# A change to a kernel

A Trainium2 kernel in raw Bass. Each change is traced through the code before it is run; then its result is given, and at the end why.

## The inputs

From the reference program:

~~~python
D_MODEL = 1024
BATCH = 1
SEQ = 256
DEPTH = 1
HEAD_DIM = 64
ATTN_GROUPS = ((128, 1), (512, 4), (2048, 16))
N_GROUPS = len(ATTN_GROUPS)
ATTN_HEADS_PER_GROUP = 4
ATTN_GROUP_WIDTH = ATTN_HEADS_PER_GROUP * HEAD_DIM
Q_BLOCK = 128
ROPE_THETA = 10000.0
RWKV_HEADS = 8
RWKV_WIDTH = RWKV_HEADS * HEAD_DIM
DECAY_LORA = 32
ICLR_LORA = 32
GATE_LORA = 96
RWKV_GN_EPS = 64e-5
D_FF = 4 * D_MODEL
PLE_DIM = 256
NORM_EPS = 1e-6
ATTN_QKV_COLS = 3 * N_GROUPS * ATTN_GROUP_WIDTH
RWKV_SPLITS = (RWKV_WIDTH, 2 * RWKV_WIDTH, 3 * RWKV_WIDTH,
               3 * RWKV_WIDTH + DECAY_LORA, 3 * RWKV_WIDTH + DECAY_LORA + ICLR_LORA)
RWKV_COLS = 3 * RWKV_WIDTH + DECAY_LORA + ICLR_LORA + GATE_LORA
GATE_COLS = 2 * D_MODEL
IN_COLS = ATTN_QKV_COLS + RWKV_COLS + GATE_COLS
SB_HEADS = 4
DSA_HEADS = 4
NSA_HEADS = 4
BRANCH_WIDTH = 4 * HEAD_DIM
IDX_HEADS = 4
IDX_DIM = 64
DSA_TOPK = 256
CMP_LEN = 32
CMP_STRIDE = 16
CMP_HIDDEN = 128
SEL_LEN = 64
SEL_TOPN = 16
WINDOW = 512
def setup_inputs(seed=0):
    out = dict(first_inputs(seed))
    for name, value in second_inputs(seed + 1).items():
        if name != "x":
            out[name + "_2"] = value
    return out
def setup_inputs(seed=0):
    import zlib
    import numpy as np
    out = dict(_drawn_inputs(seed))
    spreads = {}
    factors = {'rwkv_k_k': 6.16,
     'rwkv_k_a': 3.393,
     'rwkv_ln_w': 3.925,
     'rwkv_ln_b': 4.059,
     'mix_post_norm': 3.843,
     'ffn_pre_norm': 4.05,
     'ffn_post_norm': 4.598,
     'ple_post_norm': 4.829,
     'norm_mix_2': 3.307,
     'cmp_pos_k_2': 8.0,
     'cmp_w1_k_2': 3.588,
     'cmp_w2_k_2': 3.198,
     'cmp_pos_v_2': 6.583,
     'norm_mem_q_2': 8.0,
     'norm_mem_kv_2': 8.0,
     'norm_ffn_2': 2.813}
    for name, (base, spread) in spreads.items():
        noise = np.random.default_rng([zlib.crc32(name.encode()), seed]).standard_normal(out[name].shape)
        drawn = base * np.exp(spread * noise) if base else spread * noise
        out[name] = __import__('jax').numpy.asarray(drawn.astype(out[name].dtype))
    for name, factor in factors.items():
        out[name] = (out[name] * factor).astype(out[name].dtype)
    return out
~~~

## The kernel

This version passes the check below. Parts that the changes do not touch are left out, as marked.

~~~python
from contextlib import ExitStack
import itertools
import math
import numpy as np
import concourse.bass as bass
from concourse import mybir
F32 = mybir.dt.float32
F32R = mybir.dt.float32r
I32 = mybir.dt.int32
ALU = mybir.AluOpType
ACT = mybir.ActivationFunctionType
AX = mybir.AxisListType.X
NEG = -1e30
TAKEN = -3e38
EPS = 1e-6
# ... lines 16 to 97 left out
    def up(self, *name, by=1):
        self.n += by
        assert self.value.setdefault(name, self.n) == self.n, (self.handle, name)
        return self.handle
    def land(self, *name):
        return self.up(*name, by=16)
    def at(self, *name):
        assert self.value[name] if Count.known else True, name
        return self, self.value.get(name, 0)
# ... lines 107 to 110 left out
    def wait_ge(self, count, value):
        if self.past.get(count, 0) < value:
            self.past[count] = value
            self.e.wait_ge(count.handle, value)
class Blank:
    def then_inc(self, sem, by=1):
        return self
    def wait_ge(self, sem, value):
        return self
# ... lines 120 to 141 left out
    def beside(self, main, side, lag):
        more = self.go("side", side)
        n = 0
        while self.go("main", main):
            n += 1
            if n > lag and more:
                more = self.go("side", side)
        while more:
            more = self.go("side", side)
# ... lines 151 to 206 left out
def program(nc, A, consts, vecs, pt, out):
    with ExitStack() as ctx:
# ... lines 209 to 213 left out
        PSUM = ctx.enter_context(nc.psum_tensor("psum", [128, 8, 512], F32))
        OR, OC = 0, 6 * 2048
# ... lines 216 to 218 left out
        OPE = OU + 2048
        P = OPE + 2048
# ... lines 221 to 226 left out
        for n, (off, size) in enumerate(PARTS):
            with ExitStack() as st:
                if off:
                    st.enter_context(nc.sbuf_tensor(f"before{n}", [128, off], F32))
# ... lines 231 to 235 left out
        def view(off, n):
            for x, a, b in ((low, 0, P), (mid_, P, P + 11776), (high, P + 11776, P + 31264)):
                if a <= off and off + n <= b:
                    return x[:, off - a:off - a + n]
            assert False, (off, n)
        def view3(off, a, b):
            return view(off, a * b).rearrange("p (a b) -> p a b", a=a)
        def rview(off, n):
            size, a, x = min((size, a, m) for m, (x, (a, size)) in enumerate(zip(parts_mem, PARTS)) if a <= off and off + n <= a + size)
            return parts_mem[x][:, off - a:off - a + n]
# ... lines 246 to 258 left out
        def half_of(x, i, n):
            return x[:, i, 512 * n:512 * n + 512]
# ... lines 261 to 266 left out
        norm_ss = {(tag, i): small(6) for tag in ("x", "ff", "pg", "in2", "mq", "mk", "fn", "fi") for i in range(2)}
# ... lines 268 to 277 left out
        pE = view3(OPE, 2, 1024)
# ... lines 279 to 323 left out
        H = view3(P + 7168, 2, 1024)
        XN = view3(P + 9216, 2, 1024)
        xr = view3(P + 23552, 2, 1024)
        o_d = out[0].rearrange("(i p) d -> p i d", p=128)
        x_d = A["x"][0].rearrange("(i p) d -> p i d", p=128)
        gain = {"ff": view(P, 1024), "pg": view(P + 1024, 1024), "in2": view(P + 2048, 1024), "fi": view(P + 28672, 1024)}
        half_rows = [slice(0, 64), slice(64, 128)]
        hid1 = view3(P + 11776, 32, 256)
# ... lines 332 to 337 stand in the diff
        def rope_to(n):
            return RC[:, 6:10:3, :] if n == 5 else RC[:, 10:11, :] if n == 6 else RC[:, 2 * (n - 2):2 * (n - 2) + 2, :]
# ... lines 340 to 368 left out
        mq = view3(P + 17920, 2, 256)
# ... lines 370 to 374 left out
        def slot_at(n):
            return OPE if n == 6 else P + 28200 if n == 7 else OR + 2048 * n
# ... lines 377 to 423 left out
        ST = {"st1": Stream("st1", w_in, slots_1, [s for _, s in slots_1], rview3(OR + 2048 * 3, 8, 256), ulr,
# ... lines 425 to 431 left out
        HEAD = {"ff": (2, plan_f), "in2": (3, plan_2), "fn": (2, plan_n)}
        DOWN = {"dn1": (A["w_ff_out"][0], hid1, 32, P + 3072, P + 19968), "dn2": (A["w_ffn_out_2"][0], hid2, 22, P + 3072, P + 17408)}
        WO = {"wo1": (A["w_out"][0], [P + 15360 + 2048 * n for n in range(4)], mHi, mLo),
# ... lines 435 to 443 left out
        gain_in = {k: count("gain_" + k) for k in ("ff", "pg", "in2", "fi")}
        slot_in = [count(f"slot_in{n}") for n in range(8)]
        ple_pe, ple_act = count("ple_pe"), count("ple_act")
        seam_pe, seam_act, seam_dve, seam_pool = [count("seam_" + n) for n in ("pe", "act", "dve", "pool")]
# ... lines 448 to 455 left out
        wo_pe, wo_act, wo_dve = [count("wo_" + n) for n in ("pe", "act", "dve")]
        down_pe, down_act, down_dve = [count("down_" + n) for n in ("pe", "act", "dve")]
# ... lines 458 to 462 left out
        mem_pe, mem_act, mem_dve = [count("mem_" + n) for n in ("pe", "act", "dve")]
# ... lines 464 to 469 left out
        def held(*name):
            return SLOT.get(name, 0)
        def up_wl(tag, k):
            return rview(slot_at(held(tag, k // 2)), 2048)[:, 1024 * (k % 2):1024 * (k % 2) + 1024]
        def sync_program(e):
            q = Waits(e)
            tenant = [()] * 8
            def cols(W, c0, w, k0, nk, d0, width):
                src = W[128 * k0:128 * (k0 + nk), c0:c0 + w].rearrange("(k p) n -> p k n", p=128)
                return lambda n: (slot3(n, nk, width)[:, :, d0:d0 + w], src)
            def load(name, n, pieces, *until):
                for event in tenant[n]:
                    q.wait_ge(*event)
                for j, piece in enumerate(pieces):
                    o, src = piece(n)
                    e.dma_start(o, src).then_inc(slot_in[n].land(*name, *([j] if j + 1 < len(pieces) else [])), 16)
                tenant[n] = until
                SLOT[name] = n
            def stream(tag, turn):
                st = ST[tag]
                for j, (pieces, _) in enumerate(st.slots):
                    load((tag, j), turn[j % 3], [cols(*p) for p in pieces], main_pe.at(tag, j, 1))
            def head(tag, W, slots):
                for n, s in enumerate(slots):
                    load((tag, "head", n), s, [cols(W, c0, w, 0, 8, d0, 256) for c0, w, d0 in HEAD[tag][1][n][0]], head_pe.at(tag, n))
# ... lines 495 to 501 stand in the diff
                    load((tag, n), ring[(at + n) % 6], [cols(W, 0, 1024, 2 * n, 2, 0, 1024)], down_pe.at(tag, 1, 2 * n + 1))
            for n in range(2):
                _, src = cols(A["w_ple"][0], 512 * n, 512, 0, 2, 512 * n, 1024)(0)
# ... lines 505 to 513 left out
            e.dma_start(xr, x_d).then_inc(xr_in.land("xr"), 16)
            q.wait_ge(*up_dve.at("m", 1, 1))
            for tag, name in (("ff", "mix_post_norm"), ("pg", "ffn_post_norm"), ("in2", "ple_post_norm")):
                e.dma_start(gain[tag], A[name].rearrange("a n -> (a n)").partition_broadcast(128)).then_inc(gain_in[tag].land("gain"), 16)
# ... lines 518 to 525 left out
            tenant[6] = (seam_dve.at("in2", 1, "pt", 1), seam_act.at("in2", 1, "ps", 1))
            def up2(b, n):
                load((b, 0), n, [cols(A["w_up_2"][0, b], 0, 1024, 0, 2, 0, 1024)], up_pe.at(b, 1, 1))
# ... lines 529 to 535 stand in the diff
                                        A[name][0][1024 * s:1024 * s + 1024, :].rearrange("(l d) n -> d l n", d=64)).then_inc(w1_in.land(h, s), 16)
                    for o, name in ((0, "cmp_w2_k_2"), (64, "cmp_w2_k_2"), (128, "cmp_w2_v_2"), (192, "cmp_w2_v_2")):
                        e.dma_start(cw2[:, o:o + 64], A[name][0]).then_inc(cw2_in.land(o), 16)
# ... lines 539 to 547 left out
            squares("wo2", (5, 1, 4), 1)
            w_kv = A["w_mem_kv_2"][0]
            load(("mem_k",), 2, [cols(w_kv, 0, 256, 0, 8, 0, 256)], mem_pe.at("k"))
            load(("mem_q",), 3, [cols(A["w_mem_q_2"][0], 0, 256, 0, 8, 0, 256)], mem_pe.at("q"))
# ... lines 552 to 558 stand in the diff
            for j, (pieces, _) in enumerate(ST["fn"].slots):
                load(("fn", j), ring[(2 + j) % 6], [cols(A["w_ffn_in_2"][0], *p[1:]) for p in pieces], main_pe.at("fn", j, 1))
            down("dn2", ring, 22)
            q.wait_ge(*seam_dve.at("fi", 0, "y"))
            e.dma_start(o_d[:, 0, :], XN[:, 0, :]).then_inc(out_done.land(0), 16)
            q.wait_ge(*seam_dve.at("fi", 1, "y"))
            e.dma_start(o_d[:, 1, 512:1024], half_of(XN, 1, 1)).then_inc(out_done.land(1, 1), 16)
            q.wait_ge(*out_done.at(1, 0))
        def tensor_program(e, turns):
            q = Waits(e)
            free = {b: () for b in range(8)}
            pa, pg = itertools.cycle((2, 3, 4)), itertools.cycle((0, 1))
            def bank(b):
                for event in free[b]:
                    q.wait_ge(*event)
                return PSUM[:, b, :]
# ... lines 575 to 602 left out
            def seam(tag, i, at_once=False):
                yield
                if at_once:
                    for _ in turn(tag, i, XN):
                        pass
                    yield
                    yield
                else:
                    yield from turn(tag, i, XN)
# ... lines 612 to 617 left out
            def head(tag, banks, freed, late):
                slots, plan = HEAD[tag]
# ... lines 620 to 639 left out
            def feature_chunk(st, j, b, widths, freed, late):
                p = bank(b)
                hi, lo_ = st.hi3(j), rslot3(held(st.tag, j), *st.shape(j)[0:2])
# ... lines 643 to 666 left out
            def wide_chunk(st, j, b, freed):
                hi, lo_ = st.hi3(j), rslot3(held(st.tag, j), *st.shape(j)[0:2])
# ... lines 669 to 687 left out
            def token_range(st, j0, n, w, freed, late):
                nk = 8 // n
                banks = [next(pg), next(pg)]
                for s in range(n):
                    j = j0 + s
                    hi, lo_ = st.hi3(j), rslot3(held(st.tag, j), *st.shape(j)[0:2])
                    for i in range(2):
# ... lines 695 to 705 left out
                                if (s, i, kk) == (0, 0, 1):
                                    late()
                                yield
# ... lines 709 to 717 stand in the diff
                        k, c = 4 * (n // 2) + kk, slice(512 * kk, 512 * kk + 512)
                        q.wait_ge(*wo_dve.at(tag, "lo", n, kk // 2))
                        q.wait_ge(*wo_act.at(tag, "th", i, k // 4))
                        l = WO[tag][2][:, k, 128 * i:128 * i + 128]
                        mm(PSUM[:, banks[n % 2], :], l, hi[:, c], k == 0, False)
# ... lines 723 to 742 stand in the diff
                base = o + 1280 * (k % 3) if k < K - 8 else o_tail + 1280 * (k - K + 8)
                wh, ah = rview(base, 1024), rview(base + 1024, 256)
                wl = rview(OR + 2048 * held(tag, k // 2) + 1024 * (k % 2), 1024)
                al = rview(P + 11776 + 256 * k, 256)
# ... lines 747 to 754 left out
            def down_part(tag, i, k):
                down_half(tag, i, k, 0)
                down_half(tag, i, k, 1).then_inc(down_pe.up(tag, i, k), 1)
# ... lines 758 to 762 left out
                        down_part(tag, 1, k)
            def down_second(tag, read):
# ... lines 765 to 771 stand in the diff
                        yield
            def down_columns(tag):
# ... lines 774 to 778 left out
                t.then_inc(down_pe.up(tag, 1, "half"), 1)
                for k in range(K - 8, K):
                    down_half(tag, 1, k, 1).then_inc(down_pe.up(tag, 1, k), 1)
                    if k % 4 == 3:
                        yield
            def nothing(*_):
                pass
            q.wait_ge(*pt_in.at("pt"))
# ... lines 787 to 815 left out
            def gate(r, late):
                yield from token_range(st1, GATE_AT[r], 2, 512, lambda i: [main_act.at("g1", r, i)], late)
# ... lines 818 to 821 left out
            def rwkv():
                def product(name, h, l, r, freed):
                    b = next(rw_bank)
                    p = bank(b)
                    for j in range(2):
                        t = mm(p[:, 256 * j:256 * j + 256], l(2 * h + j), r(2 * h + j), True, True)
                    t.then_inc(rw_pe.up(name, h), 1)
                    free[b] = [freed]
# ... lines 830 to 1215 left out
            def ff_in(tag):
                yield from head(tag, (0, 1, 2), lambda n: [main_dve.at(tag, n)], nothing)
                n = HEAD[tag][0]
                for j in range(len(ST[tag].slots)):
                    if ST[tag].wide(j):
                        yield from wide_chunk(ST[tag], j, 4 + 2 * (j % 2), [main_dve.at(tag, n + j, "x")])
                    else:
                        yield from feature_chunk(ST[tag], j, (n + j) % 4, [128, 128], [main_dve.at(tag, n + j)], nothing)
            def seam_gate(i):
                yield
# ... lines 1226 to 1232 stand in the diff
            def rotate2(n):
                if n >= 2:
                    m = 1 if n == 6 else 2
# ... lines 1236 to 1438 left out
            def two_norms():
                rows = seam("mq", 0)
# ... lines 1441 to 1452 left out
            def product(name, b, rhs, event, freed):
# ... lines 1454 to 1471 left out
            pm = [itertools.cycle((2, 3, 4)), itertools.cycle((5, 6, 7))]
# ... lines 1473 to 1524 left out
            def mem_out(i, banks):
# ... lines 1526 to 1533 left out
                t.then_inc(mem_pe.up("y", i), 1)
# ... lines 1535 to 1541 left out
        def scalar_program(e, turns):
            q = Waits(e)
            pa, pg = itertools.cycle((2, 3, 4)), itertools.cycle((0, 1))
            def bank(b):
                return PSUM[:, b, :]
            def act(o, a, f, bias=0.0, scale=1.0, accum=None):
                if accum is None:
                    return e.activation(o, a, f, bias=bias, scale=scale)
                return e.activation(o, a, f, bias=bias, scale=scale, accum_out=accum)
            def copy(o, a):
                return e.activation(o, a, ACT.Copy)
            def square(tag, i, src, dst):
                act(dst, src, ACT.Square, accum=norm_ss[tag, i][:, 3:4]).then_inc(seam_act.up(tag, i, "ns"), 1)
            def halves_square(tag, i, made):
                for n in range(2):
# ... lines 1557 to 1565 stand in the diff
                    q.wait_ge(*wo_pe.at(tag, "t", i, b))
                    act(WO[tag][2][:, 4 * b:4 * b + 4, 128 * i:128 * i + 128], quarters(bank(n)), ACT.Identity,
                        scale=1.0 if tag == "pg" else 0.5).then_inc(wo_act.up(tag, "th", i, b), 1)
                    yield
            def split(st, j, parts=(0, 1)):
# ... lines 1571 to 1573 left out
                whole, hi = slot3(held(st.tag, j), nk, width), st.hi3(j)
# ... lines 1575 to 1577 left out
                for h in parts:
                    r = slice(nk // 2 * h, nk // 2 * (h + 1))
                    copy(hi[:, r, 0:w], whole[:, r, 0:w]).then_inc(split_act.up(st.tag, j, h), 1)
            def split_u(st, i):
                a = slice(128 * i, 128 * i + 128)
                for b in range(2):
                    q.wait_ge(*seam_dve.at(head_of[st.tag], i, b))
                copy(st.uh[:, :, a], uT[:, :, a]).then_inc(split_act.up(st.tag, "u", i), 1)
            head_of = {"st1": "x", "ff": "ff", "st2": "in2", "fn": "fn"}
            def head(tag, st, read):
                slots, plan = HEAD[tag]
                apart = st.both is not None
# ... lines 1590 to 1627 left out
            def split_wo(tag, n, *events):
                whole, hi = slot(held(tag, n)), rview(WO[tag][1][n], 2048)
                q.wait_ge(*landed(tag, n))
                for event in events:
                    q.wait_ge(*event)
                for h in range(2):
                    c = slice(1024 * h, 1024 * h + 1024)
                    copy(hi[:, c], whole[:, c]).then_inc(wo_act.up(tag, "hi", n, h), 1)
# ... lines 1636 to 1705 left out
            def gate(r):
                def read(i, p):
                    if r < 2:
                        q.wait_ge(*rw_pe.at("X21"))
                    act(gates_sb[:, i, 512 * r:512 * r + 512], p, ACT.Tanh, scale=0.5).then_inc(main_act.up("g1", r, i), 1)
                yield from token_range(st1, GATE_AT[r], 2, read)
# ... lines 1712 to 1928 left out
            turns.alone(turn_parts("wo1", 0))
            for n in (2, 3):
                split_wo("wo1", n, *over)
# ... lines 1932 to 1942 stand in the diff
            first_rows = block()
# ... lines 1944 to 1950 stand in the diff
                act(rl[n % 2], halves(bank(b)), ACT.Relu).then_inc(main_act.up("ff", n), 1)
            def swiglu(n, b):
                if n >= 2:
                    q.wait_ge(*main_dve.at("fn", n - 2))
                act(sl[n % 2], bank(b)[:, 0:256], ACT.Sigmoid).then_inc(main_act.up("fn", n), 1)
# ... lines 1956 to 1959 left out
            def swiglu_wide(n, b):
                low_sum("fn", n, b)
                q.wait_ge(*main_dve.at("fn", n - 2))
                q.wait_ge(*main_dve.at("fn", n, "x"))
                act(sl[n % 2], rl[n % 2][:, 0, :], ACT.Sigmoid).then_inc(main_act.up("fn", n), 1)
            def ff_in(tag, read, wide, down, hid_at):
# ... lines 1966 to 1977 left out
            def down_second():
                for _ in range(4):
# ... lines 1980 to 2007 stand in the diff
                if n < 2:
                    copy(QA[:, 2 * n:2 * n + 2, :], halves(bank(b))).then_inc(main_act.up("qa", n), 1)
# ... lines 2010 to 2048 left out
            def gates_main():
                for r in range(6):
                    def read(i, p):
                        if r >= 2:
                            q.wait_ge(*cmp_pe.at("w1", 3, 1))
                        act(half_of(gate2[r // 2], i, r % 2), p, ACT.Tanh, scale=0.5).then_inc(main_act.up("g2", r, i), 1)
# ... lines 2055 to 2165 left out
            def seam_add(tag, i):
                halves_square(tag, i, "add")
                for _ in range(3):
                    yield
            def two_norms():
                rows = seam_add("mq", 0)
# ... lines 2172 to 2176 left out
            def product(name, b, dst):
                for _ in range(3):
                    yield
                q.wait_ge(*mem_pe.at(name))
                copy(dst, halves(bank(b))).then_inc(mem_act.up(name), 1)
                yield
            turns.beside(product("k", 0, memK), seam_add("mq", 1), 2)
            turns.alone(product("q", 1, mq))
            pm = [itertools.cycle((2, 3, 4)), itertools.cycle((5, 6, 7))]
# ... lines 2186 to 2225 left out
        def vector_program(e, turns):
            q = Waits(e)
            pa, pg = itertools.cycle((2, 3, 4)), itertools.cycle((0, 1))
            def bank(b):
                return PSUM[:, b, :]
            tt = e.tensor_tensor
            def ts(o, a, s1, s2, op0, op1):
                return e.tensor_scalar(o, a, s1, s2, op0, op1) if op1 is not None else e.tensor_scalar(o, a, s1, None, op0)
            def stt(o, a, s, b, op0, op1):
                return e.scalar_tensor_tensor(out=o, in0=a, scalar=s, in1=b, op0=op0, op1=op1)
            def norm(tag, i, src, dst):
                ss, rs = norm_ss[tag, i], norm_ss[tag, i][:, 4:5]
                if tag in ("x", "mk"):
                    q.wait_ge(*seam_act.at(tag, i, "ns"))
                    ts(rs, ss[:, 3:4], 1.0 / 1024, EPS, ALU.mult, ALU.add).then_inc(seam_dve.up(tag, i, "nm"), 1)
                else:
                    q.wait_ge(*seam_act.at(tag, i, "ns", 0))
                    ts(rs, ss[:, 3:4], 1.0 / 1024, EPS, ALU.mult, ALU.add).then_inc(seam_dve.up(tag, i, "n0"), 1)
                    q.wait_ge(*seam_act.at(tag, i, "ns", 1))
                    q.wait_ge(*seam_dve.at(tag, i, "n0"))
                    stt(rs, ss[:, 5:6], 1.0 / 1024, rs, ALU.mult, ALU.add).then_inc(seam_dve.up(tag, i, "nm"), 1)
                q.wait_ge(*seam_pool.at(tag, i, "nr"))
                for n in range(2):
                    c = slice(512 * n, 512 * n + 512)
# ... lines 2250 to 2271 stand in the diff
                    q.wait_ge(*seam_pe.at(tag, i, b))
                    tt(dst[:, 4 * b:4 * b + 4, 128 * i:128 * i + 128], quarters(bank(n)), bc(vec(name, 4 * b, 4), 128), ALU.mult) \
                        .then_inc(seam_dve.up(tag, i, b), 1)
                    yield
            def turn_parts(tag, i):
                a = slice(128 * i, 128 * i + 128)
                for b in range(2):
                    n = 5 + (2 * i + b) % 3
                    q.wait_ge(*wo_act.at(tag, "th", i, b))
                    stt(WO[tag][3][:, 4 * b:4 * b + 4, a], quarters(bank(n)), 1.0 if tag == "pg" else 0.5,
                        WO[tag][2][:, 4 * b:4 * b + 4, a].bitcast(F32), ALU.mult, ALU.subtract) \
                        .then_inc(wo_dve.up(tag, "tl", i, b), 1)
# ... lines 2284 to 2294 left out
            def split_u(st, tag, i):
                a = slice(128 * i, 128 * i + 128)
                q.wait_ge(*split_act.at(st.tag, "u", i))
                if st.ul is ulr and tag is not None:
                    q.wait_ge(*head_pe.at(tag, 0 if i == 0 else HEAD[tag][0] - 1))
                tt(st.ul[:, :, a], uT[:, :, a], st.uh[:, :, a].bitcast(F32), ALU.subtract).then_inc(split_dve.up(st.tag, "u", i), 1)
            def head(tag, st, read, late):
                slots, plan = HEAD[tag]
                apart = st.both is not None
                for i in range(2):
# ... lines 2305 to 2311 stand in the diff
                            if n == 0:
                                split_u(st, tag, 1 if apart else 0)
                                split(st, 0)
                            if n == slots - 1 and not apart:
# ... lines 2316 to 2338 left out
            def split_wo(tag, n, parts=(0, 1)):
                whole, hi, lo_ = slot(held(tag, n)), rview(WO[tag][1][n], 2048), rview(slot_at(held(tag, n)), 2048)
                for h in parts:
                    c = slice(1024 * h, 1024 * h + 1024)
                    q.wait_ge(*wo_act.at(tag, "hi", n, h))
                    tt(lo_[:, c], whole[:, c], hi[:, c].bitcast(F32), ALU.subtract).then_inc(wo_dve.up(tag, "lo", n, h), 1)
# ... lines 2345 to 2398 left out
            def gate(r, late):
                yield from token_range(st1, GATE_AT[r], 2, nothing, late)
# ... lines 2401 to 2569 left out
                        e.tensor_copy(TL[i][lower], o[half_rows[1 - i]]).then_inc(rw_dve.up("S", i), 1)
# ... lines 2571 to 2681 left out
            def up(tag, events, read, ring=pg):
                for i in range(2):
                    for n in range(2):
                        p = bank(next(ring))
                        q.wait_ge(*up_pe.at(tag, i, n))
                        for event in events:
                            q.wait_ge(*event)
                        read(i, n, p)
                        yield
            def read_a(i, n, p):
                stt(half_of(mt, i, n), half_of(gates_sb, i, n), 1.0, p, ALU.add, ALU.mult).then_inc(up_dve.up("a", i, n), 1)
            def read_r(i, n, p):
                x = tm[2 * i + n]
                stt(x, half_of(gates_sb, i, 2 + n), 1.0, p, ALU.add, ALU.mult).then_inc(up_dve.up("r", i, n), 1)
                q.wait_ge(*up_dve.at("a", i, n))
                q.wait_ge(*up_dve.at("r", i, n))
                tt(half_of(mt, i, n), half_of(mt, i, n), x, ALU.add).then_inc(up_dve.up("m", i, n), 1)
# ... lines 2699 to 2707 left out
            turns.alone(turn_parts("wo1", 0))
            for n in (2, 3):
                split_wo("wo1", n)
# ... lines 2711 to 2727 stand in the diff
            def sums(tag, n, b):
                if n >= 2:
                    q.wait_ge(*main_dve.at(tag, n - 2))
                q.wait_ge(*main_act.at(tag, n, "x"))
                tt(rl[n % 2], PSUM[:, b:b + 2, 0:256], rh[n % 2], ALU.add).then_inc(main_dve.up(tag, n, "x"), 1)
            def relu2_wide(n, b):
                sums("ff", n, b)
                q.wait_ge(*main_dve.at("ff", n, "x"))
                stt(hid1[:, 2 * n:2 * n + 2, :], rl[n % 2], 0.0, rl[n % 2], ALU.max, ALU.mult).then_inc(main_dve.up("ff", n), 1)
            def swiglu_wide(n, b):
                if n < 22:
                    sums("fn", n, b)
                if n - 1 > HEAD["fn"][0]:
                    m = n - 1
                    s, x = sl[m % 2], rl[m % 2]
                    q.wait_ge(*main_act.at("fn", m))
                    tt(s, s, x[:, 0, :], ALU.mult).then_inc(main_dve.up("fn", m, "a"), 1)
                    q.wait_ge(*main_dve.at("fn", m, "a"))
                    tt(hid2[:, m, :], s, x[:, 1, :], ALU.mult).then_inc(main_dve.up("fn", m), 1)
            def swiglu(n, b):
                p, s = bank(b), sl[n % 2]
                q.wait_ge(*main_act.at("fn", n))
                tt(s, s, p[:, 0:256], ALU.mult).then_inc(main_dve.up("fn", n, "a"), 1)
                q.wait_ge(*main_dve.at("fn", n, "a"))
                tt(hid2[:, n, :], s, p[:, 256:512], ALU.mult).then_inc(main_dve.up("fn", n), 1)
            def ff_in(tag, read, wide, down):
# ... lines 2754 to 2763 left out
                for k in range(2, DOWN[tag][2]):
                    split_down(tag, k)
            def down_second():
# ... lines 2767 to 2793 stand in the diff
            st2 = ST["st2"]
            def rotate2(n):
# ... lines 2796 to 2798 left out
            def read_vt(i, p):
# ... lines 2800 to 2809 left out
                ts(g12[:, 12 * i:12 * i + 12], g12[:, 12 * i:12 * i + 12], 0.5, 0.5, ALU.mult, ALU.add).then_inc(main_dve.up("vt2", i, "g"), 1)
                ts(wsc[:, 4 * i:4 * i + 4], p[:, 460:464], 0.0625, None, ALU.mult, None).then_inc(main_dve.up("vt2", i), 1)
# ... lines 2812 to 2818 left out
            def read_up2(b):
                def read(i, n, p):
                    m, g = half_of(mt2, i, n), half_of(gate2[b], i, n)
                    stt(g, g, 1.0, p, ALU.add, ALU.mult).then_inc(up_dve.up(b, i, n, *(["read"] if b else [])), 1)
                    if b:
                        q.wait_ge(*up_dve.at(b, i, n, "read"))
                        q.wait_ge(*up_dve.at(b - 1, i, n))
                        tt(m, m, g, ALU.add).then_inc(up_dve.up(b, i, n), 1)
# ... lines 2827 to 3024 left out
            first_rows = block()
            for _ in range(3):
# ... lines 3027 to 3040 stand in the diff
                    yield from turn("mk", i, "norm_mem_kv_2", memT)
                yield
                yield
                yield from rows
            turns.beside(block(), two_norms(), 3)
# ... lines 3046 to 3052 stand in the diff
                nm, den, rden = sm_mem[i]
                E = mem_E[i]
                zero = ca[:, 0:1].broadcast_to([128, 256])
                banks = [bank(next(pm[i])) for _ in range(2)]
                for h in range(4):
                    q.wait_ge(*mem_pe.at("s", i, h % 2))
# ... lines 3059 to 3073 left out
                turns.go("mem", s)
            turns.drive(*sides)
            def mem_out():
# ... lines 3077 to 3084 stand in the diff
                ss, rs = norm_ss["fi", i][:, 3:4], norm_ss["fi", i][:, 4:5]
                q.wait_ge(*down_pe.at("dn2", i, 21))
                for n in range(2):
                    tt(half_of(H, i, n), half_of(H, i, n), bank(banks[n]), ALU.add).then_inc(seam_dve.up("fi", i, "add", n), 1)
                q.wait_ge(*seam_act.at("fi", i, "ns"))
                ts(rs, ss, 1.0 / 1024, EPS, ALU.mult, ALU.add).then_inc(seam_dve.up("fi", i, "nm"), 1)
                q.wait_ge(*seam_pool.at("fi", i, "nr"))
                q.wait_ge(*gain_in["fi"].at("gain"))
                stt(XN[:, i, :], H[:, i, :], rs, gain["fi"], ALU.mult, ALU.mult).then_inc(seam_dve.up("fi", i, "y"), 1)
            def last_half(n, b):
                tt(half_of(H, 1, n), half_of(H, 1, n), bank(b), ALU.add).then_inc(seam_dve.up("fi", 1, "add", n), 1)
                q.wait_ge(*seam_dve.at("fi", 1, "add", n))
                tt(half_of(XN, 1, n), half_of(H, 1, n), gain["fi"][:, 512 * n:512 * n + 512], ALU.mult).then_inc(seam_dve.up("fi", 1, "hg", n), 1)
            final(0, (0, 2))
            turns.alone(down_second())
            ss = norm_ss["fi", 1]
            q.wait_ge(*down_pe.at("dn2", 1, "half"))
            last_half(0, 1)
            q.wait_ge(*seam_act.at("fi", 1, "sq", 0))
            ts(ss[:, 2:3], ss[:, 0:1], 1.0 / 1024, EPS, ALU.mult, ALU.add).then_inc(seam_dve.up("fi", 1, "pm"), 1)
            q.wait_ge(*down_pe.at("dn2", 1, 21))
# ... lines 3106 to 3112 left out
        def gpsimd_program(e, turns):
            q = Waits(e)
            tt = e.tensor_tensor
            def root(tag, i, name, made, at):
                rs = norm_ss[tag, i][:, at:at + 1]
                q.wait_ge(*seam_dve.at(tag, i, made))
                tt(rs, rs, mh, ALU.pow).then_inc(seam_pool.up(tag, i, name), 1)
            def head(tag, st, read, late):
                slots, plan = HEAD[tag]
# ... lines 3122 to 3154 left out
            def nothing(*_):
# ... lines 3156 to 3176 left out
            def gate(r, late):
                yield from token_range(st1, GATE_AT[r], 2, late)
# ... lines 3179 to 3223 left out
            def seam(tag, i, post, more=3):
                if post:
                    root(tag, i, "pr", "pm", 2)
                root(tag, i, "nr", "nm", 4)
                yield from steps(3)
# ... lines 3229 to 3232 left out
            turns.beside(steps(11), seam("ff", 0, True), 9)
            def ff_in(tag):
                st = ST[tag]
                yield from head(tag, st, nothing, nothing)
                for j in range(len(st.slots)):
                    yield from feature_chunk(st, j, [128, 128], nothing, nothing)
            def seam_gate(i):
                root("pg", i, "pr", "pm", 2)
                yield from steps(3)
# ... lines 3242 to 3287 left out
            def two_norms():
                rows = seam("mq", 0, False)
# ... lines 3290 to 3297 left out
            turns.beside(steps(4), seam("mq", 1, False), 2)
# ... lines 3299 to 3304 left out
            turns.beside(steps(2), seam("fn", 0, False), 99)
# ... lines 3306 to 3317 left out
        for f, turns in zip((gpsimd_program, scalar_program, tensor_program, vector_program), logs):
            f(Blank(), turns)
        for turns in logs:
# ... lines 3321 to 3324 left out
        block = ctx.enter_context(nc.Block())
# ... lines 3326 to 3346 left out
def kernel(**inputs):
# ... lines 3348 to 3363 left out
    pt = nc.dram_tensor("pt_dram", (128, 2, 256), _mybir.dt.float32, kind="ExternalInput").ap()
# ... lines 3365 to 3367 left out
~~~

## The check

Each version is built for the chip and then run in the instruction-level simulator with its race detector on. The run must end, and the outputs must be finite and agree with the reference within bounds. A version can fail by a data race, a semaphore race, a deadlock, NaN or inf, wrong values, a read of memory that it has not written, or a refusal by the build. The simulator fills memory that was never written with NaN and refuses most reads of bytes that still belong to an earlier tile. The race detector takes semaphore waits and drains, with what follows from them, as order. Queue order serves between TensorE's matmuls and transposes, except in the row-tile case below; on another engine it does not order a compute instruction's write after an earlier compute instruction's read, whatever the distance. It also counts as data races, when nothing orders them, two engines on one PSUM bank and 32-partition quadrant, reads included; two matmuls from different row tiles of one tiling mode into one bank and quadrant; and two Pool instructions in which different Q7 cores both read or both write the same 16 partitions, the cores being counted from each operand's start partition. A wait on an engine's compute instruction covers its earlier compute instructions. Most reads of SBUF or PSUM bytes last written under another tensor's name are refused, padding included.

## Change 1, to the kernel above

~~~diff
--- before.py
+++ after.py
@@ -332,6 +332,7 @@
         rl = [view3(P + 512 * i, 2, 256) for i in range(2)]
         rh = [view3(P + 30208 + 512 * i, 2, 256) for i in range(2)]
         gh, gl = rview3(P + 5120, 8, 256), rview3(OU, 8, 256)
+        squared = [view(P + 30208 + 512 * n, 512) for n in range(2)]
         gate2 = [view3(P + 11776 + 2048 * b, 2, 1024) for b in range(3)]
         RC = view3(P + 17920, 11, 256)
         QA = view3(P + 20736, 4, 256)
@@ -495,7 +496,7 @@
             def squares(tag, slots, n0=0):
                 W = WO[tag][0]
                 for n, s in enumerate(slots, n0):
-                    load((tag, n), s, [cols(W, 512 * (n % 2), 512, 4 * (n // 2), 4, 0, 512)], wo_pe.at(tag, "y", 1))
+                    load((tag, n), s, [cols(W, 512 * (n % 2), 512, 4 * (n // 2), 4, 0, 512)], wo_pe.at(tag, "y", 1, 1))
             def down(tag, ring, at):
                 W, K = DOWN[tag][0], DOWN[tag][2]
                 for n in range(K // 2):
@@ -529,7 +530,7 @@
             for j, (pieces, _) in enumerate(st.slots):
                 load(("st2", j), (0, 5, 3)[j % 3], [cols(*p) for p in pieces], main_pe.at("st2", j, 1))
                 if j == 0:
-                    q.wait_ge(*wo_pe.at("pg", "y", 1))
+                    q.wait_ge(*wo_pe.at("pg", "y", 1, 1))
                     for h, name in enumerate(("cmp_w1_k_2", "cmp_w1_v_2")):
                         for s in range(2):
                             e.dma_start(w1_sb[64 * h:64 * h + 64, 16 * s:16 * s + 16, :],
@@ -552,7 +553,7 @@
             load(("mem_v",), 0, [cols(w_kv, 256, 256, 0, 8, 0, 256)], mem_pe.at("v"))
             for n in range(2):
                 load(("mem_o", n), (5, 1)[n], [cols(A["w_mem_o_2"][0], 512 * n, 512, 0, 2, 0, 512)], mem_pe.at("y", 1))
-            q.wait_ge(*wo_pe.at("wo2", "y", 1))
+            q.wait_ge(*wo_pe.at("wo2", "y", 1, 1))
             e.dma_start(gain["fi"], A["norm_final_2"].partition_broadcast(128)).then_inc(gain_in["fi"].land("gain"), 16)
             ring = (4, 2, 3, 0, 5, 1)
             head("fn", A["w_ffn_in_2"][0], ring[:2])
@@ -709,9 +710,8 @@
                         if s == n - 1:
                             free[banks[i]] = freed(i)
             def block(tag, i, banks):
-                for n in range(4):
-                    wn = held(tag, n)
-                    hi, lo_ = rview(WO[tag][1][n], 2048), rview(slot_at(wn), 2048)
+                def square(n):
+                    hi, lo_ = rview(WO[tag][1][n], 2048), rview(slot_at(held(tag, n)), 2048)
                     if n < 2:
                         bank(banks[n])
                     for kk in range(4):
@@ -723,20 +723,33 @@
                         mm(PSUM[:, banks[n % 2], :], l, lo_[:, c], False, False)
                         if kk % 2:
                             yield
-                for b in range(2):
-                    q.wait_ge(*wo_dve.at(tag, "tl", i, b))
-                for n in range(4):
+                def rest(n):
                     hi = rview(WO[tag][1][n], 2048)
+                    q.wait_ge(*wo_dve.at(tag, "tl", i, n // 2))
                     for kk in range(4):
                         k, c = 4 * (n // 2) + kk, slice(512 * kk, 512 * kk + 512)
                         t = mm(PSUM[:, banks[n % 2], :], WO[tag][3][:, k, 128 * i:128 * i + 128], hi[:, c], False, k == 7)
-                    if n < 3:
-                        yield
-                t.then_inc(wo_pe.up(tag, "y", i), 1)
+                    if n >= 2:
+                        t.then_inc(wo_pe.up(tag, "y", i, n - 2), 1)
+                if i == 0:
+                    for n in range(4):
+                        yield from square(n)
+                    for n in range(4):
+                        rest(n)
+                        if n < 3:
+                            yield
+                else:
+                    for h in range(2):
+                        for n in (h, 2 + h):
+                            yield from square(n)
+                        for n in (h, 2 + h):
+                            rest(n)
+                            if n < 3:
+                                yield
                 for n in range(2):
-                    free[banks[n]] = [y_read[tag](i, n)]
-            y_read = {"wo1": lambda i, n: seam_dve.at("ff", i, "pt", n), "pg": lambda i, n: seam_act.at("in2", i, "sg", n),
-                      "wo2": lambda i, n: seam_dve.at("mq", i, "add", n)}
+                    free[banks[n]] = y_read[tag](i, n)
+            y_read = {"wo1": lambda i, n: [seam_dve.at("ff", i, "pt", n), seam_act.at("ff", i, "ps", n)],
+                      "pg": lambda i, n: [seam_act.at("in2", i, "sg", n)], "wo2": lambda i, n: [seam_dve.at("mq", i, "add", n)]}
             head_of = {"ff": "ff", "in2": "in2", "fn": "fn"}
             def down_half(tag, i, k, n):
                 _, _, K, o, o_tail = DOWN[tag]
@@ -765,7 +778,7 @@
                 K = DOWN[tag][2]
                 for i in range(2):
                     for n in range(2):
-                        free[(0, 2, 1, 3)[2 * i + n]] = [read(i, n)]
+                        free[(0, 2, 1, 3)[2 * i + n]] = read(i, n)
                 for k in range(K - 8, K):
                     down_part(tag, 1, k)
                     if k % 2:
@@ -1226,7 +1239,7 @@
                 yield from turn_parts("pg", i, H, seam_dve.at("pg", i, "h", 1))
             turns.beside(ff_in("ff"), seam("ff", 1, True), 3)
             down_first("dn1")
-            turns.beside(down_second("dn1", lambda i, n: seam_dve.at("pg", i, "pt", n)), seam_gate(0), 3)
+            turns.beside(down_second("dn1", lambda i, n: [seam_dve.at("pg", i, "pt", n), seam_act.at("pg", i, "ps", n)]), seam_gate(0), 3)
             turns.beside(block("pg", 0, (0, 2)), seam_gate(1), 8)
             turns.beside(block("pg", 1, (1, 3)), seam("in2", 0), 9)
             st2 = ST["st2"]
@@ -1557,9 +1570,8 @@
                     q.wait_ge(*seam_dve.at(tag, i, made, n))
                     act(half_of(XN, i, n), half_of(H, i, n), ACT.Square, accum=norm_ss[tag, i][:, 3 + 2 * n:4 + 2 * n]) \
                         .then_inc(seam_act.up(tag, i, "ns", n), 1)
-            def post_square(tag, i, y):
-                for n in range(2):
-                    act(half_of(XN, i, n), y[n], ACT.Square, accum=norm_ss[tag, i][:, n:n + 1]).then_inc(seam_act.up(tag, i, "ps", n), 1)
+            def post_square(tag, i, n, y):
+                act(squared[n], y, ACT.Square, accum=norm_ss[tag, i][:, n:n + 1]).then_inc(seam_act.up(tag, i, "ps", n), 1)
             def turn_parts(tag, i):
                 for b in range(2):
                     n = 5 + (2 * i + b) % 3
@@ -1932,11 +1944,10 @@
             def block():
                 for _ in range(8 + 3):
                     yield
-            def seam(tag, i, events, y, x_at=None):
-                for event in events:
-                    q.wait_ge(*event)
-                if y is not None:
-                    post_square(tag, i, y)
+            def seam(tag, i, banks):
+                for n in range(2):
+                    q.wait_ge(*wo_pe.at("wo1", "y", i, n))
+                    post_square(tag, i, n, bank(banks[n]))
                 halves_square(tag, i, "h")
                 for _ in range(3):
                     yield
@@ -1944,7 +1955,7 @@
             for _ in range(3):
                 turns.go("wo", first_rows)
             turns.beside(first_rows, turn_parts("wo1", 1), 1)
-            turns.beside(block(), seam("ff", 0, [wo_pe.at("wo1", "y", 0)], [bank(0), bank(2)]), 9)
+            turns.beside(block(), seam("ff", 0, (0, 2)), 9)
             def relu2(n, b):
                 if n >= 2:
                     q.wait_ge(*main_dve.at("ff", n - 2))
@@ -1980,28 +1991,38 @@
                     yield
             def seam_gate(i):
                 q.wait_ge(*down_pe.at("dn1", i, 31))
-                post_square("pg", i, [bank(b) for b in ((0, 2), (1, 3))[i]])
+                for n in range(2):
+                    post_square("pg", i, n, bank((0, 2, 1, 3)[2 * i + n]))
                 split_wo("pg", 2 + i)
                 yield
                 yield from turn_parts("pg", i)
             turns.beside(ff_in("ff", relu2, lambda n, b: low_sum("ff", n, b), "dn1", lambda k: main_dve.at("ff", k // 2)),
-                         seam("ff", 1, [wo_pe.at("wo1", "y", 1)], [bank(1), bank(3)]), 3)
+                         seam("ff", 1, (1, 3)), 3)
             down_first("dn1", lambda k: main_dve.at("ff", k // 2), main_pe.at("ff", 13, 1))
             split_wo("pg", 0, down_pe.at("dn1", 0, 31))
             split_wo("pg", 1)
             turns.beside(down_second(), seam_gate(0), 3)
             turns.beside(block(), seam_gate(1), 8)
             def seam_ple(i, banks):
-                q.wait_ge(*wo_pe.at("pg", "y", i))
                 for b in range(2):
                     q.wait_ge(*wo_pe.at("pg", "t", i, b))
-                for n in range(2):
+                def gate(n):
+                    q.wait_ge(*wo_pe.at("pg", "y", i, n))
                     act(half_of(XN, i, n), bank(banks[n]), ACT.Sigmoid).then_inc(seam_act.up("in2", i, "sg", n), 1)
-                for n in range(2):
+                def gated(n):
                     q.wait_ge(*seam_dve.at("in2", i, "pe", n))
-                    act(half_of(XN, i, n), half_of(pE, i, n), ACT.Square, accum=norm_ss["in2", i][:, n:n + 1]) \
-                        .then_inc(seam_act.up("in2", i, "ps", n), 1)
-                yield from seam("in2", i, [], None)
+                    post_square("in2", i, n, half_of(pE, i, n))
+                if i == 0:
+                    for step in (gate, gated):
+                        for n in range(2):
+                            step(n)
+                else:
+                    for n in range(2):
+                        gate(n)
+                        gated(n)
+                halves_square("in2", i, "h")
+                for _ in range(3):
+                    yield
             turns.beside(block(), seam_ple(0, (0, 2)), 9)
             st2 = ST["st2"]
             def read2(n, b):
@@ -2250,22 +2271,22 @@
                     ts(dst[:, c], src[:, c], rs, None, ALU.mult, None).then_inc(seam_dve.up(tag, i, "xn", n), 1)
             def nothing(*_):
                 pass
-            def post_norm(tag, i, y, h, hsrc, between=nothing):
+            def gained(tag, i, n, y):
+                q.wait_ge(*gain_in[tag].at("gain"))
+                tt(half_of(XN, i, n), y, gain[tag][:, 512 * n:512 * n + 512], ALU.mult).then_inc(seam_dve.up(tag, i, "pt", n), 1)
+            def post_norm(tag, i, h, hsrc, between=nothing):
                 ss, rs = norm_ss[tag, i][:, 0:2], norm_ss[tag, i][:, 2:3]
+                q.wait_ge(*seam_act.at(tag, i, "ps", 0))
+                ts(rs, ss[:, 0:1], 1.0 / 1024, EPS, ALU.mult, ALU.add).then_inc(seam_dve.up(tag, i, "pa"), 1)
                 q.wait_ge(*seam_act.at(tag, i, "ps", 1))
-                tt(rs, ss[:, 0:1], ss[:, 1:2], ALU.add).then_inc(seam_dve.up(tag, i, "pa"), 1)
                 q.wait_ge(*seam_dve.at(tag, i, "pa"))
-                ts(rs, rs, 1.0 / 1024, EPS, ALU.mult, ALU.add).then_inc(seam_dve.up(tag, i, "pm"), 1)
+                stt(rs, ss[:, 1:2], 1.0 / 1024, rs, ALU.mult, ALU.add).then_inc(seam_dve.up(tag, i, "pm"), 1)
                 between(0)
                 q.wait_ge(*seam_pool.at(tag, i, "pr"))
-                q.wait_ge(*gain_in[tag].at("gain"))
-                for n in range(2):
-                    c = slice(512 * n, 512 * n + 512)
-                    stt(XN[:, i, c], y[n], rs, gain[tag][:, c], ALU.mult, ALU.mult).then_inc(seam_dve.up(tag, i, "pt", n), 1)
-                between(1)
                 for n in range(2):
                     q.wait_ge(*seam_dve.at(tag, i, "pt", n))
-                    tt(half_of(h, i, n), half_of(hsrc, i, n), half_of(XN, i, n), ALU.add).then_inc(seam_dve.up(tag, i, "h", n), 1)
+                    stt(half_of(h, i, n), half_of(XN, i, n), rs, half_of(hsrc, i, n), ALU.mult, ALU.add).then_inc(seam_dve.up(tag, i, "h", n), 1)
+                between(1)
             def turn(tag, i, name, dst):
                 for b in range(2):
                     n = 5 + (2 * i + b) % 3
@@ -2305,7 +2326,7 @@
                     for n in range(slots):
                         for _ in plan[n][1]:
                             yield
-                        if i == 0 and n == slots - 1 and apart:
+                        if i == 0 and n == slots - 1 and tag == "fn":
                             split_u(st, tag, 0)
                         if i == 1:
                             late(n)
@@ -2711,17 +2732,26 @@
             def block():
                 for _ in range(8 + 3):
                     yield
-            def seam(tag, i, banks):
+            def out_gained(i, n):
+                q.wait_ge(*wo_pe.at("wo1", "y", i, n))
+                gained("ff", i, n, bank((0, 2, 1, 3)[2 * i + n]))
+            def seam(tag, i):
+                for n in range(i, 2):
+                    out_gained(i, n)
                 q.wait_ge(*xr_in.at("xr"))
-                post_norm(tag, i, [bank(b) for b in banks], H, xr)
+                post_norm(tag, i, H, xr)
                 norm(tag, i, H[:, i, :], XN[:, i, :])
+                if i == 0:
+                    out_gained(1, 0)
                 yield
                 yield from turn(tag, i, "ffn_pre_norm", uT)
+                if i == 1:
+                    split_u(ST[tag], tag, 0)
             first_rows = block()
             for _ in range(3):
                 turns.go("wo", first_rows)
             turns.beside(first_rows, turn_parts("wo1", 1), 1)
-            turns.beside(block(), seam("ff", 0, (0, 2)), 9)
+            turns.beside(block(), seam("ff", 0), 9)
             def relu2(n, b):
                 q.wait_ge(*main_act.at("ff", n))
                 tt(hid1[:, 2 * n:2 * n + 2, :], halves(bank(b)), rl[n % 2], ALU.mult).then_inc(main_dve.up("ff", n), 1)
@@ -2767,27 +2797,42 @@
                 for _ in range(4):
                     yield
             def seam_gate(i):
-                y = [bank(b) for b in ((0, 2), (1, 3))[i]]
+                q.wait_ge(*down_pe.at("dn1", i, 31))
+                for n in range(2):
+                    gained("pg", i, n, bank((0, 2, 1, 3)[2 * i + n]))
                 if i == 0:
-                    post_norm("pg", 0, y, H, H)
+                    post_norm("pg", 0, H, H)
                     split_wo("pg", 2)
                 else:
-                    post_norm("pg", 1, y, H, H, lambda h: split_wo("pg", 3, (h,)))
+                    post_norm("pg", 1, H, H, lambda h: split_wo("pg", 3, (h,)))
                 yield
                 yield from turn_parts("pg", i)
-            turns.beside(ff_in("ff", relu2, relu2_wide, "dn1"), seam("ff", 1, (1, 3)), 3)
+            turns.beside(ff_in("ff", relu2, relu2_wide, "dn1"), seam("ff", 1), 3)
             down_first("dn1")
             split_wo("pg", 0)
             split_wo("pg", 1)
             turns.beside(down_second(), seam_gate(0), 3)
             turns.beside(block(), seam_gate(1), 8)
+            def ple_gated(i, n):
+                q.wait_ge(*seam_act.at("in2", i, "sg", n))
+                tt(half_of(pE, i, n), half_of(pE, i, n), half_of(XN, i, n), ALU.mult).then_inc(seam_dve.up("in2", i, "pe", n), 1)
+            def ple_gained(i, n):
+                q.wait_ge(*seam_dve.at("in2", i, "pe", n))
+                gained("in2", i, n, half_of(pE, i, n))
             def seam_ple(i):
                 q.wait_ge(*ple_act.at(1, 1))
-                for n in range(2):
-                    q.wait_ge(*seam_act.at("in2", i, "sg", n))
-                    tt(half_of(pE, i, n), half_of(pE, i, n), half_of(XN, i, n), ALU.mult).then_inc(seam_dve.up("in2", i, "pe", n), 1)
-                post_norm("in2", i, [half_of(pE, i, 0), half_of(pE, i, 1)], H, H)
+                if i == 0:
+                    for step in (ple_gated, ple_gained):
+                        for n in range(2):
+                            step(i, n)
+                else:
+                    ple_gained(1, 0)
+                    ple_gated(1, 1)
+                    ple_gained(1, 1)
+                post_norm("in2", i, H, H)
                 norm("in2", i, H[:, i, :], XN[:, i, :])
+                if i == 0:
+                    ple_gated(1, 0)
                 yield
                 yield from turn("in2", i, "norm_mix_2", uT)
             turns.beside(block(), seam_ple(0), 9)
@@ -3027,14 +3072,14 @@
                 turns.go("wo", first_rows)
             turns.beside(first_rows, fill(), 0)
             def seam_add(tag, i, event, banks, name):
-                q.wait_ge(*event)
                 for n in range(2):
+                    q.wait_ge(*event(n))
                     tt(half_of(H, i, n), half_of(H, i, n), bank(banks[n]), ALU.add).then_inc(seam_dve.up(tag, i, "add", n), 1)
                 norm(tag, i, H[:, i, :], XN[:, i, :])
                 yield
                 yield from turn(tag, i, name, uT)
             def two_norms():
-                rows = seam_add("mq", 0, wo_pe.at("wo2", "y", 0), (0, 2), "norm_mem_q_2")
+                rows = seam_add("mq", 0, lambda n: wo_pe.at("wo2", "y", 0, n), (0, 2), "norm_mem_q_2")
                 next(rows)
                 yield
                 for i in range(2):
@@ -3046,7 +3091,7 @@
             def product():
                 for _ in range(4):
                     yield
-            turns.beside(product(), seam_add("mq", 1, wo_pe.at("wo2", "y", 1), (1, 3), "norm_mem_q_2"), 2)
+            turns.beside(product(), seam_add("mq", 1, lambda n: wo_pe.at("wo2", "y", 1, n), (1, 3), "norm_mem_q_2"), 2)
             turns.alone(product())
             pm = [itertools.cycle((2, 3, 4)), itertools.cycle((5, 6, 7))]
             def mem_side(i):
@@ -3077,8 +3122,8 @@
                 for _ in range(2):
                     yield
             turns.alone(mem_out())
-            turns.beside(mem_out(), seam_add("fn", 0, mem_pe.at("y", 0), (0, 2), "norm_ffn_2"), 99)
-            turns.beside(ff_in("fn", swiglu, swiglu_wide, "dn2"), seam_add("fn", 1, mem_pe.at("y", 1), (1, 3), "norm_ffn_2"), 2)
+            turns.beside(mem_out(), seam_add("fn", 0, lambda n: mem_pe.at("y", 0), (0, 2), "norm_ffn_2"), 99)
+            turns.beside(ff_in("fn", swiglu, swiglu_wide, "dn2"), seam_add("fn", 1, lambda n: mem_pe.at("y", 1), (1, 3), "norm_ffn_2"), 2)
             swiglu_wide(22, 0)
             down_first("dn2")
             def final(i, banks):
~~~

### Trace

1. The diff, hunk by hunk.
- a. New `squared[n]`, SBUF view at `P + 30208 + 512*n`, 512 wide, the same offsets as `rh[n]`.
- b-d. Sync waits on `wo_pe (tag,"y",1)` become `(tag,"y",1,1)`.
- e. Tensor `block` is split into `square(n)` and `rest(n)`. Row 1 runs in order n = 0,2,1,3. `wo_pe "y"` is raised per half. `free` takes lists, and `y_read["wo1"]` gains `seam_act "ps"`.
- f-g. `down_second` frees banks 0,2,1,3 on both `"pt"` and `"ps"`.
- h. Scalar `post_square` handles one half and writes `squared[n]`.
- i-j. Scalar `seam` waits on `wo_pe ("wo1","y",i,n)` per half, banks (0,2) and (1,3).
- k. Scalar `seam_gate` loops over banks. `seam_ple` is split into `gate` and `gated`.
- l. Vector: new `gained` writes `XN = y*gain` and raises `"pt"`. `post_norm` applies `rs` in the final `stt`.
- m. Vector `head`: `split_u` condition becomes `tag == "fn"`.
- n. Vector `seam` with `out_gained`. `split_u` moves behind `turn` for i = 1.
- o. Vector `seam_gate` waits on `down_pe` and calls `gained`. `ple_gated` and `ple_gained` are added.
- p-r. `seam_add` waits per half through `event(n)`.

2. Event names. `rest(2)` raises `(tag,"y",i,0)` and `rest(3)` raises `(tag,"y",i,1)`. In both orders `rest(3)` holds the last matmul, so `"y",1,1` marks the same point as the old `"y",1`. The Trainium skill, "TensorE: Matmul & The Clock Gate", states that matmuls complete in program order. The sync waits b-d therefore still cover every read of the weight slots.

3. Turn counts. Each `square` yields twice. For i = 0 that gives 8 yields plus 3 from `rest` = 11. For i = 1, h = 0 gives 4 + 2 (n = 0, 2) and h = 1 gives 4 + 1 (n = 1 only), which is 11 again. This matches `range(8 + 3)` on the other engines.

4. Accumulation in row 1, banks (1,3). h = 0 uses `banks[n % 2]` = bank 1 only. `square(0)` covers k = 0..3 with the start flag at `k == 0`, `square(2)` covers k = 4..7, and `rest(0)`, `rest(2)` end at `k == 7`. h = 1 does the same on bank 3. `bank(banks[n])` is still called at n = 0 and n = 1, before each bank's first write. `rest(n)` waits on `"tl", i, n // 2`, the block of `WO[tag][3]` that holds its k. The sums are complete and unmixed.

5. Arithmetic of `post_norm`. `rs = ss0/1024 + EPS`, then `ss1/1024 + rs`, which equals the old `(ss0+ss1)/1024 + EPS`. `h = XN*rs + hsrc` with `XN = y*gain` equals the old `y*rs*gain + hsrc`. In `gained` one input is PSUM or SBUF and the other is SBUF, and the output is SBUF, which is legal. The final `stt` has SBUF operands that all start at partition 0.

6. Readers of bank 0 after block ("wo1", 0). The old code had ScalarE read the bank in `post_square`. VectorE read it only after `q.wait_ge(*seam_act.at(tag, i, "ps", 1))` and the pool root, so the two reads were ordered. The new code reads as follows.
- Scalar `seam("ff",0,(0,2))`, n = 0: `q.wait_ge(*wo_pe.at("wo1","y",0,0))`, then `act(squared[0], bank(0), ACT.Square, ...)`.
- Vector `seam("ff",0)`: `range(0, 2)` calls `out_gained(0,0)`, which waits on `wo_pe.at("wo1","y",0,0)` and, in `gained`, on `gain_in["ff"]`. It then runs `tt(half_of(XN,0,0), bank(0), gain...)`.

Both read `PSUM[:, 0, :]` on all 128 partitions. Does anything order them?

7. VectorE after ScalarE? The first vector wait on `seam_act "ps"` is in `post_norm`, after both `out_gained` calls. The earlier vector waits on ScalarE, `wo_act "th"` in `turn_parts("wo1",1)` and `"hi"` in `split_wo`, name instructions that stand before the Square in the scalar program. They do not cover it. The gain comes from a DMA issued after `up_dve.at("m",1,1)`, which also precedes the Square.

8. ScalarE after VectorE? Between the previous scalar work and the Square there is only the `wo_pe` wait. That increment sits on the last matmul of `rest(2)`, and the vector `tt` itself waits on it, so it cannot carry an order after the `tt`. No scalar wait names `"pt"` before the Square. The two reads of bank 0 hang on one common event and are unordered in both directions. The check counts two engines on one bank and quadrant as a data race, reads included. The Trainium skill, "PSUM — Partial Sum Buffer", states that a ScalarE read beside a VectorE read of one bank and quadrant raises a collision error. The widened `free` lists in e and g fit this picture: they make TensorE wait for two readers that are no longer chained.

9. The same pattern recurs.
- Bank 2 at n = 1: both engines wait only on `("wo1","y",0,1)`.
- Bank 1: vector `out_gained(1,0)` and scalar `seam("ff",1,(1,3))` both wait on `("wo1","y",1,0)`. The vector call follows only scalar events that stand before that Square, and the scalar Square has no wait on `"pt",1,0`.
- `seam_gate(0)`: both engines wait on `down_pe.at("dn1",0,31)` and read banks 0 and 2.
- `seam_gate(1)`: the same on banks 1 and 3.

10. `seam_ple`. Only ScalarE reads the bank there (Sigmoid into `XN`). `ple_gated` waits on `"sg"`, and `ple_gained` waits on `"pe"` before it overwrites `XN`. The scalar Square and `gained` both only read `pE`, which is SBUF. `ple_gated(1,0)` is issued before `turn("in2",0)` and needs scalar `gate(0)` of row 1. That call needs `wo_pe ("pg","y",1,0)`, which block ("pg",1) raises after 6 yields, ahead of lag 9. Where scalar `seam_ple(1)` is placed is left out, so a cycle cannot be judged.

11. `squared` against `rh`. The two share bytes. The writers of `rh` (`low_sum` among them) are left out. `squared[n]` is also rewritten by successive Squares. Between rows, ScalarE waits, directly or through TensorE, on `seam_dve "h"`, which follows `"ps",1`, so those rewrites are ordered. Nothing reads `squared`. Space does not grow, since 30208 + 1024 = 31232 ≤ 31264.

12. Early `out_gained(1,0)`. It writes `XN[:,1,0:512]` and waits on TensorE's `rest(2)` of row 1, which needs `"tl",1,0` and `"tl",1,1` from vector `turn_parts("wo1",1)`. Those come earlier in the vector program, so there is no cycle. The last reader of row 1 of `XN` is in lines left out.

13. `split_u`. For "ff" it now runs after `turn("ff",1)`, with `seam` started at once and resumed behind lag 3. Which streams have `both` set, and when TensorE needs `split_dve "u",0`, are left out. For "in2", `apart` cannot be read either. `seam_add` reads each bank with VectorE alone, after that half's `"y"` event for "mq" and the row's for "fn".

14. Weighing. Steps 6-8 show unordered ScalarE and VectorE reads of PSUM bank 0 at `seam("ff",0)`. The missing order is structural, so it holds on every schedule, and it comes before every doubtful place in steps 10, 11 and 13. The expected first failure is a data race in the form of a PSUM bank conflict on bank 0 after block ("wo1", 0).

Verdict before the run: it fails with a data race (chance of passing: 5 in 100).

### Result

The version failed with a data race.

~~~text
PsumBankConflict: PSUM bank conflict (core 0): DVE READ(psum) and the earlier Activation READ(psum) both use PSUM bank 0, partitions 0-31, and nothing orders them: the earlier instruction is Activation instruction #214 and engine DVE is only synchronized with Activation instructions through #213.
Prior Instruction I-833 : ACT Activation wait:S[wo_pe]>=5 out=[dt.float32@high_set+18432:[[19488, 128], [1, 512]], dt.float32@low_set+16915:[[21440, 128], [1, 1]]] in=[dt.float32@psum_set:[[4096, 128], [1, 512]], 0, 1, 0] func=ActivationFunctionType.Square  update:S[seam_act]++1
Current Instruction I-8084 : DVE TensorTensor wait:S[gain_ff]>=16 out=[dt.float32@mid_set+9216:[[11776, 128], [1, 512]]] in=[dt.float32@psum_set:[[4096, 128], [1, 512]], dt.float32@mid_set:[[11776, 128], [1, 512]]] op=AluOpType.mult  update:S[seam_dve]++1
~~~

## Trying a fix

Steps 6 to 8 found this: I-833 is ScalarE's `Square` of bank 0, I-8084 VectorE's `gained`, synchronized only through Activation #213, one short of #214. Step 9's places share it. Here ScalarE is made to wait for `"pt"`.

~~~diff
--- before.py
+++ after.py
@@ -1948,4 +1948,5 @@
                 for n in range(2):
                     q.wait_ge(*wo_pe.at("wo1", "y", i, n))
+                    q.wait_ge(*seam_dve.at(tag, i, "pt", n))
                     post_square(tag, i, n, bank(banks[n]))
                 halves_square(tag, i, "h")
@@ -1993,4 +1994,5 @@
                 q.wait_ge(*down_pe.at("dn1", i, 31))
                 for n in range(2):
+                    q.wait_ge(*seam_dve.at("pg", i, "pt", n))
                     post_square("pg", i, n, bank((0, 2, 1, 3)[2 * i + n]))
                 split_wo("pg", 2 + i)
~~~

Each `Square` of a PSUM half now follows VectorE's `"pt"` on that half, for "ff" and "pg", both rows. VectorE needs `"ps"` only in `post_norm`, after both `"pt"` increments, so the new waits close no cycle there. No count or space changes. Still open are the left-out users of `squared`'s bytes, the moved `split_u`, and `ple_gated(1, 0)`, which waits for a ScalarE side whose placement is left out. Chance of passing: 70 in 100.

The patched version passed the check.

The run confirms the order of VectorE's product before ScalarE's `Square`; the patched version was not run on a chip. It cures the fault and keeps the change. Each such Square now also waits behind `gained`, so behind the gain's DMA; an overlap on one bank was the fault itself. The second edit, for "pg", was not tested alone.

## Why change 1 failed

The rule comes from the check and the message: two engines on one PSUM bank and quadrant conflict, reads included. Before the change, the vector read followed `q.wait_ge(*seam_act.at(tag, i, "ps", 1))`, so it came after ScalarE's.

On a chip the two reads could overlap and go wrong: the Trainium skill, "PSUM — Partial Sum Buffer", states that overlapping ScalarE and VectorE reads of one bank and quadrant raise a collision error and mostly return wrong data.

The trace in hindsight. The forecast was right. Steps 6 to 8 decided it. One count in step 10 is false: in row 1 of `block`, `rest(2)` raises `"y", 1, 0` after five yields (two for each of `square(0)` and `square(2)`, one after `rest(0)`), not six; it is still ahead of lag 9. Step 9's further conflicts were not run, but the two added waits on `"pt"` order each of them. For bank 1 the conflict stays open: scalar `split_u` waits on `seam_dve.at(head_of[st.tag], i, b)`, for row 0 of "ff" raised after `out_gained(1, 0)`, and where it is called is left out. Steps 10 to 13 rested on left-out lines: the placement of scalar `seam_ple(1)`, the writers of `rh`, the last reader of row 1 of `XN`, and `both`. The patched version keeps `squared`, the moved `split_u`, the early `ple_gated(1, 0)` and the early `out_gained(1, 0)`, so those doubts close for the simulator's check only.

To carry over. When a change moves a VectorE read of a PSUM bank ahead of the wait that tied it to ScalarE's read of that bank, check that waits, direct or through other engines, still order one read after the other where both touch the same 32-partition quadrant. A shared wait on the TensorE producer orders each reader after the write, not after the other reader.
